# A change to a kernel

A Trainium2 kernel in Tile for eight cores. Each change is traced through the code before it is run; then its result is given, and at the end why.

## The inputs

From the reference program:

~~~python
D_MODEL = 1024
BATCH = 1
SEQ = 256
DEPTH = 1
HEAD_DIM = 64
MOBA_HEADS = 8
MOBA_BLOCK = 256
MOBA_TOPK = 3
MOBA_QCHUNK = 128
MOBA_W = MOBA_HEADS * HEAD_DIM
DIL_GROUPS = ((128, 1), (512, 4), (2048, 16))
DIL_HEADS_PER_GROUP = 4
DIL_HEADS = DIL_HEADS_PER_GROUP * len(DIL_GROUPS)
DIL_W = DIL_HEADS * HEAD_DIM
DIL_OUT_W = DIL_HEADS_PER_GROUP * HEAD_DIM
CONV_WIDTH = 512
CONV_K = 3
N_BRANCH = 3
SPLIT_SIZES = (MOBA_W, MOBA_W, MOBA_W, DIL_W, DIL_W, DIL_W,
               CONV_WIDTH, CONV_WIDTH, CONV_WIDTH, N_BRANCH * D_MODEL)
IN_COLS = sum(SPLIT_SIZES)
D_FF = 2816
FFN_CONV_K = 3
DN_ALPHA = (2 * DEPTH) ** 0.25
DN_BETA = (8 * DEPTH) ** -0.25
LN_EPS = 1e-5
kernel_name = "hybrid_moba_dilated_shortconv_deepnorm"
_drawn_inputs = setup_float32
def setup_float32(seed: int = 0) -> dict:
    key = jax.random.key(0)
    ks = jax.random.split(key, 16)
    nrm = lambda k, shape, sc: jax.random.normal(k, shape, jnp.float32) * sc
    L = DEPTH
    return {
        "x": nrm(ks[0], (BATCH, SEQ, D_MODEL), 1.0),
        "w_in": nrm(ks[1], (L, D_MODEL, IN_COLS), D_MODEL ** -0.5),
        "w_short_conv": nrm(ks[2], (L, CONV_K, CONV_WIDTH), CONV_K ** -0.5),
        "w_moba_proj": nrm(ks[3], (L, MOBA_W, D_MODEL), MOBA_W ** -0.5),
        "w_dil_proj": nrm(ks[4], (L, DIL_OUT_W, D_MODEL), DIL_OUT_W ** -0.5),
        "w_conv_proj": nrm(ks[5], (L, CONV_WIDTH, D_MODEL), CONV_WIDTH ** -0.5),
        "w_mix_out": nrm(ks[6], (L, D_MODEL, D_MODEL), DN_BETA * D_MODEL ** -0.5),
        "ln1_g": 1.0 + nrm(ks[7], (L, D_MODEL), 0.02),
        "ln1_b": nrm(ks[8], (L, D_MODEL), 0.02),
        "w_up": nrm(ks[9], (L, D_MODEL, 2 * D_FF), D_MODEL ** -0.5),
        "w_ffn_conv": nrm(ks[10], (L, FFN_CONV_K, 2 * D_FF), FFN_CONV_K ** -0.5),
        "b_ffn_conv": nrm(ks[11], (L, 2 * D_FF), 0.02),
        "w_down": nrm(ks[12], (L, D_FF, D_MODEL), DN_BETA * D_FF ** -0.5),
        "ln2_g": 1.0 + nrm(ks[13], (L, D_MODEL), 0.02),
        "ln2_b": nrm(ks[14], (L, D_MODEL), 0.02),
    }
def setup_float32(seed=0):
    import zlib
    import numpy as np
    out = dict(_drawn_inputs(seed))
    spreads = {}
    factors = {'ln1_g': 2.75, 'ln1_b': 2.862, 'b_ffn_conv': 7.015, 'ln2_g': 2.738, 'ln2_b': 2.873}
    for name, (base, spread) in spreads.items():
        noise = np.random.default_rng([zlib.crc32(name.encode()), seed]).standard_normal(out[name].shape)
        drawn = base * np.exp(spread * noise) if base else spread * noise
        out[name] = __import__('jax').numpy.asarray(drawn.astype(out[name].dtype))
    for name, factor in factors.items():
        out[name] = (out[name] * factor).astype(out[name].dtype)
    return out
def setup_inputs():
    return {k: jnp.asarray(v).astype(jnp.bfloat16) for k, v in setup_float32(0).items()}
~~~

## The kernel

This version passes the check below.

~~~python
from contextlib import ExitStack
import numpy as np
import ml_dtypes
from concourse import mybir, bass
BF = mybir.dt.bfloat16
F32 = mybir.dt.float32
ACT = mybir.ActivationFunctionType
OP = mybir.AluOpType
AX = mybir.AxisListType
ALPHA = 2.0 ** 0.25
EPS = 1e-5
NEG = -1.0e30
def input_shard_spec():
    return {"w_conv_proj": (None, None, ("core_a", "core_b", "hbm"))}
def _mask_table():
    t = np.zeros((2, 128, 6, 128), np.float32)
    j = np.arange(128)
    for s in range(2):
        q = (2 * j + s)[:, None]
        own = (2 * j + s)[None, :]
        oth = (2 * j + 1 - s)[None, :]
        ok = [
            q >= own,
            q >= oth,
            (q >= own) & (q - own <= 128),
            (q >= oth) & (q - oth <= 128),
            (q >= own) & ((q - own) % 16 == 0),
            (q >= own) & ((q - own) % 4 == 0),
        ]
        for b, m in enumerate(ok):
            t[s, :, b, :] = np.where(m, 0, 1)
    return t.reshape(256, 768).astype(np.uint8)
def kernel(tc, ins, outs):
    nc = tc.nc
    x = ins["x"][0]
    w_in = ins["w_in"][0]
    out = outs[0][0]
    masks_d = nc.inline_tensor(_mask_table(), "mask_table")
    pid = nc.sync.partition_id()
    pida = nc.gpsimd.partition_id()
    pidt = nc.tensor.partition_id()
    with (
        tc.sbuf_pool(name="sb", bufs=1) as sb,
        tc.psum_pool(name="ps", bufs=8) as pp,
        ExitStack() as order,
    ):
        order.enter_context(tc.manual_schedule())
        def bank(dt=F32, n=512):
            return pp.tile([128, n], dt, name="bank", tag="bank")
        wz = sb.tile([128, 512], BF, name="wz")
        nc.vector.memset(wz[:], 0.0)
        def warm(n, wb=None):
            wb = bank() if wb is None else wb
            for _ in range(n):
                nc.tensor.matmul(wb[:], lhsT=wz[:, 0:128], rhs=wz[:], start=True, stop=True)
            return wb
        scr = sb.tile([1, 8], F32, name="scr")
        nc.vector.memset(scr[:], 1.0)
        def table(func):
            nc.scalar.activation(scr[0:1, 4:5], scr[0:1, 0:1], func)
        ident = sb.tile([128, 128], BF, name="ident")
        nc.gpsimd.memset(ident[:], 0.0)
        nc.gpsimd.affine_select(
            out=ident[:], in_=ident[:], pattern=[[-1, 128]], compare_op=OP.not_equal,
            fill=1.0, base=0, channel_multiplier=1,
        )
        xt_tok = sb.tile([128, 2, 1024], BF, name="xt_tok")
        for n in range(2):
            nc.scalar.dma_start(out=xt_tok[:, n, :], in_=x[n * 128:(n + 1) * 128, :])
        table(ACT.Exp)
        why = "pid is in range(8)"
        c5 = (pid >= 5) * (pid < 7)
        off0 = nc.s_assert_within(nc.sync.snap(pid * 512 - c5 * 256), 0, 3584, skip_runtime_bounds_check_because=why)
        off1 = nc.s_assert_within(nc.sync.snap(pid * 512 + 256 + (pid >= 4) * (pid < 5) * 768 - (pid >= 5) * (pid < 6) * 256), 0, 3840, skip_runtime_bounds_check_because=why)
        wA = sb.tile([128, 8, 512], BF, name="wA")
        win_k = w_in.rearrange("(k p) n -> p k n", p=128)
        for ks in (slice(0, 2), slice(2, 4), slice(4, 6), slice(6, 8)):
            for a, off in enumerate((off0, off1)):
                nc.sync.dma_start(out=wA[:, ks, a * 256:a * 256 + 256], in_=win_k[:, ks, bass.ds(off, 256)])
        masks = sb.tile([128, 768], BF, name="masks")
        mask_u8 = sb.tile([128, 768], mybir.dt.uint8, name="mask_u8")
        nc.sync.dma_start(out=mask_u8[:], in_=masks_d[bass.ds((pid % 2) * 128, 128), :])
        wC = sb.tile([128, 8, 3, 64], BF, name="wC")
        for i, base in enumerate((4352, 4864, 3840)):
            nc.sync.dma_start(out=wC[:, :, i, :], in_=win_k[:, :, bass.ds(pid * 64 + base, 64)])
        wG = sb.tile([128, 3, 8, 128], BF, name="wG")
        def load_gate(b, kh):
            ks = slice(kh * 4, kh * 4 + 4)
            nc.sync.dma_start(out=wG[:, b, ks], in_=win_k[:, ks, bass.ds(pid * 128 + 5376 + 1024 * b, 128)])
        wPc = sb.tile([128, 4, 128], BF, name="wPc")
        nc.sync.dma_start(out=wPc[:], in_=ins["w_conv_proj"][0].rearrange("(p g) n -> p g n", g=4))
        wPd = sb.tile([64, 4, 128], BF, name="wPd")
        wPm = sb.tile([128, 4, 128], BF, name="wPm")
        def load_moba(a):
            nc.sync.dma_start(
                out=wPm[a * 64:(a + 1) * 64, :, :],
                in_=ins["w_moba_proj"][0, a * 256:(a + 1) * 256, bass.ds(pid * 128, 128)].rearrange("(h d) n -> d h n", d=64),
            )
        lnp = sb.tile([16, 128], BF, name="lnp")
        fcp = sb.tile([4, 2, 352], BF, name="fcp")
        wsp = sb.tile([3, 64], BF, name="wsp")
        gB = sb.tile([128, 256], BF, name="gB")
        bB = sb.tile([128, 256], BF, name="bB")
        nc.gpsimd.dma_start(out=wsp[:], in_=ins["w_short_conv"][0, :, bass.ds(pida * 64, 64)])
        nc.gpsimd.dma_start(out=fcp[0:3], in_=ins["w_ffn_conv"][0].rearrange("j (g n) -> j g n", g=2)[:, :, bass.ds(pida * 352, 352)])
        nc.gpsimd.dma_start(out=fcp[3:4], in_=ins["b_ffn_conv"].rearrange("o (g n) -> o g n", g=2)[:, :, bass.ds(pida * 352, 352)])
        for i, nm in enumerate(("ln1_g", "ln1_b")):
            nc.gpsimd.dma_start(out=lnp[i * 8:i * 8 + 8, :], in_=ins[nm][0].rearrange("(k p) -> k p", p=128))
        ones = sb.tile([128, 128], BF, name="ones")
        nc.gpsimd.memset(ones[:], 1.0 / 1024)
        one1 = sb.tile([128, 256], BF, name="one1")
        nc.gpsimd.memset(one1[:], 1.0)
        vT = sb.tile([128, 12, 65], BF, name="vT")
        nc.gpsimd.memset(vT[:, :, 64:65], 1.0)
        cc6 = sb.tile([128, 6], F32, name="cc6")
        nc.gpsimd.memset(cc6[:], 0.0)
        uv = sb.tile([96, 258], BF, name="uv")
        nc.gpsimd.memset(uv[:, 0:2], 0.0)
        pc = sb.tile([128, 44], F32, name="pc")
        nc.gpsimd.memset(pc[:, 20:44], 0.0)
        T = lambda name, shape: sb.tile(shape, BF, name=name)
        snd_own = T("snd_own", [128, 4, 2, 128])
        snd_oth = T("snd_oth", [128, 4, 2, 128])
        rcv_own = T("rcv_own", [128, 8, 128])
        rcv_oth = T("rcv_oth", [128, 8, 128])
        ysc = T("ysc", [64, 256])
        yrc = T("yrc", [128, 4, 256])
        ysm = T("ysm", [128, 128])
        yrm = T("yrm", [128, 8, 128])
        ysd = T("ysd", [64, 128])
        yrd = T("yrd", [64, 8, 128])
        msnd = [T(f"msnd{e}", [128, 8, 96 if e == 3 else 64]) for e in range(4)]
        mrcv = [T(f"mrcv{e}", [128, 8, 96 if e == 3 else 64]) for e in range(4)]
        z = [T(f"z{e}", [128, 4, 32]) for e in range(2)]
        xrcv = [T(f"xrcv{e}", [128, 8, 4, 32]) for e in range(2)]
        dsnd = [[T(f"dsnd{h}{b}", [128, 512]) for b in range(2)] for h in range(2)]
        drcv = [T(f"drcv{h}", [128, 8, 128]) for h in range(2)]
        osnd = T("osnd", [128, 256])
        orcv = [T(f"orcv{b}", [128, 1024]) for b in range(2)]
        shared = [t[:] for t in [rcv_own, rcv_oth, yrc, yrm, yrd] + mrcv + xrcv + drcv + orcv]
        n_sems = 5 + 4 + 2 + 4 + 2
        with tc.collective(replica_groups=[list(range(8))], shared_outs=shared, sems=n_sems) as cc:
            state = {"i": 0}
            def send(dst, src, acq, **kw):
                i = state["i"]
                state["i"] += 1
                inc = cc.remote_dma_broadcast_einops(dst, src, remote_sem=cc.sems[i], **kw)
                return lambda: cc.wait_inc(cc.sems[i], inc, acquire=[acq])
            def bcast(dst, src, acq, **kw):
                send(dst, src, acq, **kw)()
            xT = sb.tile([128, 8, 256], BF, name="xT")
            warm(5)
            for n in range(2):
                for kh in range(2):
                    pt = bank(BF, 1024)
                    for k in range(4):
                        nc.tensor.transpose(pt[:, k * 128:(k + 1) * 128], xt_tok[:, n, (kh * 4 + k) * 128:(kh * 4 + k + 1) * 128], ident[:])
                    src = pt[:, 0:512].rearrange("p (k t) -> p k t", k=4)
                    dst = xT[:, kh * 4:kh * 4 + 4, n * 128:(n + 1) * 128]
                    if kh == 0 and n == 1:
                        nc.vector.tensor_copy(dst[:, 0:2], src[:, 0:2])
                        nc.vector.tensor_copy(dst[:, 2:4], src[:, 2:4])
                    elif kh == 0:
                        nc.vector.tensor_copy(dst, src)
                    else:
                        nc.scalar.copy(dst, src)
            nc.vector.tensor_scalar(masks[:], mask_u8[:], NEG, None, OP.mult)
            a_hi = float(np.float32(ml_dtypes.bfloat16(ALPHA)))
            aI = sb.tile([128, 2, 128], BF, name="aI")
            nc.gpsimd.tensor_scalar(aI[:, 0], ident[:], a_hi, None, OP.mult)
            nc.gpsimd.tensor_scalar(aI[:, 1], ident[:], ALPHA - a_hi, None, OP.mult)
            aonf = sb.tile([128, 128], F32, name="aonf")
            nc.gpsimd.memset(aonf[:], ALPHA / 1024)
            grp = sb.tile([128, 128], F32, name="grp")
            nc.gpsimd.memset(grp[:], 0.0)
            for k in range(-3, 4):
                nc.gpsimd.affine_select(
                    out=grp[:], in_=grp[:], pattern=[[-1, 128]], compare_op=OP.not_equal,
                    fill=1.0 / 1024, base=32 * k, channel_multiplier=1,
                )
            eps = sb.tile([128, 1], F32, name="eps")
            nc.gpsimd.memset(eps[:], EPS)
            pidx = nc.s_assert_within(pida, 0, 7, skip_runtime_bounds_check_because=why)
            xo = T("xo", [128, 16, 16])
            nc.gpsimd.tensor_copy(xo[:], xT[:].rearrange("p k (b s t) -> p (k b) s t", b=2, s=8)[:, :, bass.ds(pidx, 1), :].rearrange("p a o t -> p a (o t)"))
            pq = [bank() for _ in range(4)]
            wA_h = wA[:].rearrange("p k (a h d) -> p k a h d", a=2, h=4)
            for k in range(8):
                for m in range(4):
                    for a in range(2):
                        nc.tensor.matmul(pq[m][a * 64:a * 64 + 64, 0:256], lhsT=wA_h[:, k, a, m, :], rhs=xT[:, k, :], start=(k == 0), stop=(k == 7))
            for m in range(4):
                v = pq[m][:, 0:256].rearrange("p (j s) -> p s j", s=2)
                if m % 2 == 0:
                    nc.vector.tensor_copy(snd_own[:, m], v)
                else:
                    nc.scalar.copy(snd_own[:, m], v)
            bcast(rcv_own[:], snd_own[:].rearrange("p h s j -> p (h s) j"), rcv_own[:], rearrange="R p S t -> S p R t")
            for s_ in range(2):
                nc.vector.tensor_copy(snd_oth[:, :, s_, :], snd_own[:, :, 1 - s_, :])
            bcast(rcv_oth[:], snd_oth[:].rearrange("p h s j -> p (h s) j"), rcv_oth[:], rearrange="R p S t -> S p R t")
            nc.vector.memset(wG[:, 1, 0, 0:1], 0.0)
            for b in (1, 0):
                for kh in range(2):
                    load_gate(b, kh)
            load_moba(0)
            load_moba(1)
            nc.sync.dma_start(out=wPd[:], in_=ins["w_dil_proj"][0, :, bass.ds(pid * 128, 128)].rearrange("(h d) n -> d h n", d=64))
            load_gate(2, 0)
            load_gate(2, 1)
            mm = lambda o, l, r, st=False, sp=False: nc.tensor.matmul(o, lhsT=l, rhs=r, start=st, stop=sp)
            lo = lambda t, r: t[0:64, r, :]
            hi = lambda t, r: t[64:128, r, :]
            bl = lambda b: masks[:, b * 128:(b + 1) * 128]
            X, Y, tX, tY, Z = (bank() for _ in range(5))
            mm(X[:, 0:512], ident[:], masks[:, 0:512], st=True)
            mm(Y[:, 0:256], ident[:], masks[:, 0:256], st=True)
            mm(Y[:, 256:384], ident[:], bl(5))
            mm(Z[:, 0:128], ident[:], bl(4), st=True)
            pprm = bank(BF, 1024)
            nc.tensor.transpose(pprm[0:64, 0:3], wsp[:], ident[0:3, 0:3])
            p_ch = bank()
            for k in range(8):
                nc.tensor.matmul(p_ch[:, 0:256], lhsT=wC[:, k, 0:2, :].rearrange("p a d -> p (a d)"), rhs=xT[:, k, :], start=(k == 0), stop=(k == 7))
            nc.scalar.copy(pc[0:64, 0:3], pprm[0:64, 0:3])
            fcol = lambda g, b, j: pc[0:(128 if b < 2 else 96), 20 + (b * 2 + g) * 4 + j:20 + (b * 2 + g) * 4 + j + 1]
            hcs = sb.tile([64, 256], F32, name="hcs")
            nc.scalar.copy(hcs[:], p_ch[64:128, 0:256])
            uc = sb.tile([64, 256], F32, name="uc")
            nc.vector.tensor_tensor(uc[:], p_ch[0:64, 0:256], hcs[:], OP.mult)
            ca = sb.tile([64, 256], F32, name="ca")
            p_b = bank()
            def bgate_mm(ks):
                for k in ks:
                    mm(p_b[k % 2 * 64:k % 2 * 64 + 64, 0:256], wC[:, k, 2, :], xT[:, k, :], st=(k < 2), sp=(k > 5))
            bgate_mm(range(2))
            tW, tZ = bank(), tY[:, 256:384]
            mm(X[:, 0:128], lo(rcv_own, 0), lo(rcv_own, 1))
            mm(Y[:, 0:128], hi(rcv_own, 0), hi(rcv_own, 1))
            mm(X[:, 256:384], lo(rcv_own, 3), lo(rcv_own, 5))
            mm(Y[:, 256:384], hi(rcv_own, 3), hi(rcv_own, 5))
            mm(Z[:, 0:128], lo(rcv_own, 4), lo(rcv_own, 6), sp=True)
            mm(tX[:, 0:128], lo(rcv_own, 1), lo(rcv_own, 0), st=True)
            mm(tY[:, 0:128], hi(rcv_own, 1), hi(rcv_own, 0), st=True)
            mm(X[:, 128:256], lo(rcv_own, 0), lo(rcv_oth, 1))
            mm(X[:, 384:512], lo(rcv_own, 3), lo(rcv_oth, 5), sp=True)
            mm(Y[:, 128:256], hi(rcv_own, 0), hi(rcv_oth, 1), sp=True)
            mm(tX[:, 128:256], lo(rcv_oth, 1), lo(rcv_own, 0))
            mm(tY[:, 128:256], hi(rcv_oth, 1), hi(rcv_own, 0))
            nc.vector.tensor_scalar(ca[:], uc[:], pc[0:64, 0:1], None, OP.mult)
            cj = [sb.tile([64, 256], F32, name=f"cj{j}") for j in range(1, 3)]
            for j in (1, 2):
                nc.gpsimd.memset(cj[j - 1][:, 0:j], 0.0)
                nc.scalar.activation(cj[j - 1][:, j:256], uc[:, 0:256 - j], ACT.Copy, scale=pc[0:64, j:j + 1])
            nc.gpsimd.tensor_tensor(ca[:], ca[:], cj[0][:], OP.add)
            bgate_mm(range(2, 8))
            pbs = [sb.tile([64, 256], F32, name=f"pbs{i}") for i in range(2)]
            for i in range(2):
                nc.scalar.copy(pbs[i][:], p_b[i * 64:i * 64 + 64, 0:256])
            nc.gpsimd.tensor_tensor(pbs[0][:], pbs[0][:], pbs[1][:], OP.add)
            pv = bank(BF, 1024)
            vsrc = [(rcv_own, 2), (rcv_oth, 2), (rcv_own, 4), (rcv_oth, 4), (rcv_own, 6), (rcv_own, 7)]
            vcopy = lambda a, b: nc.scalar.copy(vT[:, a:b, 0:64], pv[:, a * 64:b * 64].rearrange("p (i d) -> p i d", d=64))
            for i, (t, r) in enumerate(vsrc):
                nc.tensor.transpose(pv[:, i * 128:(i + 1) * 128], t[:, r, :], ident[:])
            vcopy(0, 4)
            mx = sb.tile([128, 8], F32, name="mx")
            mk = sb.tile([128, 768], BF, name="mk")
            mkb = lambda b: mk[:, b * 128:(b + 1) * 128]
            shift = lambda a, b, c: nc.vector.tensor_scalar(mk[:, a * 128:b * 128], masks[:, a * 128:b * 128], mx[:, c:c + 1], None, OP.subtract)
            nc.vector.reduce_max(mx[:, 0:1], X[:, 0:256], axis=AX.X)
            shift(0, 2, 0)
            nc.vector.reduce_max(mx[:, 1:2], Y[:, 0:256], axis=AX.X)
            mk1 = sb.tile([128, 256], BF, name="mk1")
            nc.vector.tensor_scalar(mk1[:], masks[:, 0:256], mx[:, 1:2], None, OP.subtract)
            nc.vector.reduce_max(mx[:, 2:3], X[:, 256:512], axis=AX.X)
            nc.vector.reduce_max(mx[:, 3:4], Y[:, 256:384], axis=AX.X)
            nc.vector.reduce_max(mx[:, 4:5], Z[:, 0:128], axis=AX.X)
            nc.vector.scalar_tensor_tensor(mx[:, 5:6], mx[:, 2:3], mx[:, 3:4], mx[:, 4:5], OP.max, OP.max)
            shift(2, 6, 5)
            tg = sb.tile([128, 3, 256], F32, name="tg")
            def gate_mm(pg, b, ks):
                for k in ks:
                    nc.tensor.matmul(pg[:, 0:256], lhsT=wG[:, b, k, :], rhs=xT[:, k, :], start=(k == 0), stop=(k == 7))
            def gate_act(pg, b):
                if b == 1:
                    nc.scalar.activation(tg[:, b, :], pg[:, 0:256], ACT.Tanh, scale=0.5)
                else:
                    nc.scalar.activation(tg[:, b, :].rearrange("p (s j) -> p s j", s=2), pg[:, 0:256].rearrange("p (j s) -> p s j", s=2), ACT.Tanh, scale=0.5)
            pT = sb.tile([128, 8, 128], BF, name="pT")
            f = lambda t: t.rearrange("p a b -> p (a b)")
            for e, (t, k, q) in enumerate(((rcv_own, 5, 3), (rcv_oth, 5, 3), (rcv_own, 6, 4))):
                mm(tW[:, e * 128:(e + 1) * 128], lo(t, k), lo(rcv_own, q), st=(e == 0))
            def exps(i, o):
                for e in range(2):
                    mm(o[:, e * 128:(e + 1) * 128], (mk, mk1)[i][:, e * 128:(e + 1) * 128], ident[:], sp=(e == 1))
                nc.scalar.activation(f(pT[:, 2 * i:2 * i + 2]), o, ACT.Exp, scale=0.125)
            vt = lambda i, a: vT[:, 2 * i + a, :]
            def attend(a):
                mm(po[:, a * 65:a * 65 + 65], pT[:, 2 * a], vt(0, a), st=True)
                mm(po[:, a * 65:a * 65 + 65], pT[:, 2 * a + 1], vt(1, a), sp=True)
            exps(0, tX[:, 0:256])
            exps(1, tY[:, 0:256])
            vcopy(4, 12)
            nc.gpsimd.tensor_tensor(ca[:], ca[:], cj[1][:], OP.add)
            nc.gpsimd.tensor_tensor(ysc[:], ca[:], pbs[0][:], OP.mult)
            got_conv = send(yrc[:], ysc[:], yrc[:], repeat="R (c g) t -> S (R c) g t", sizes={"c": 16, "g": 4})
            po, pg1 = bank(), bank()
            attend(0)
            gate_mm(pg1, 1, range(0, 2))
            attend(1)
            gate_mm(pg1, 1, range(2, 3))
            for e in range(3):
                mm(tW[:, e * 128:(e + 1) * 128], mkb(2 + e), ident[:], sp=(e == 2))
            mm(tZ, hi(rcv_own, 5), hi(rcv_own, 3), st=True)
            mm(tZ, mkb(5), ident[:], sp=True)
            nc.scalar.activation(f(pT[:, 4:7]), tW[:, 0:384], ACT.Exp, scale=0.125)
            nc.scalar.activation(pT[:, 7], tZ, ACT.Exp, scale=0.125)
            rl = sb.tile([128, 4], F32, name="rl")
            yq = sb.tile([128, 3, 64], BF, name="yq")
            pov = po[:, 0:130].rearrange("p (a d) -> p a d", a=2)
            nc.vector.reciprocal(rl[:, 0:2], pov[:, :, 64])
            nc.vector.tensor_tensor(yq[:, 0:2], pov[:, :, 0:64], rl[:, 0:2].unsqueeze(2).to_broadcast([128, 2, 64]), OP.mult)
            gate_mm(pg1, 1, range(3, 5))
            pg0, pyt = bank(), bank(BF, 1024)
            nc.tensor.transpose(pyt[:, 0:128], yq[:, 0:2].rearrange("p a d -> p (a d)"), ident[:])
            nc.vector.tensor_copy(ysm[:], pyt[:, 0:128])
            wM = sb.tile([128, 1024], BF, name="wM")
            nc.vector.memset(wM[0:1, 0:1], 0.0)
            nc.sync.dma_start(out=wM[:], in_=ins["w_mix_out"][0, bass.ds(pid * 128, 128), :])
            got_moba = send(yrm[:], ysm[:], yrm[:], repeat="R p t -> S p R t")
            got_conv()
            gate_mm(pg1, 1, range(5, 7))
            pod = bank()
            vd = [vt(2, 1), vt(3, 1), vt(5, 0), vt(4, 1)]
            for i in range(4):
                mm(pod[:, 0:65], pT[:, 4 + i], vd[i], st=(i == 0), sp=(i == 3))
            gate_mm(pg1, 1, range(7, 8))
            gate_act(pg1, 1)
            gate_mm(pg0, 0, range(0, 2))
            nc.vector.reciprocal(rl[:, 2:3], pod[:, 64:65])
            nc.vector.tensor_scalar(yq[:, 2], pod[:, 0:64], rl[:, 2:3], None, OP.mult)
            pyd = bank(BF, 1024)
            nc.tensor.transpose(pyd[0:64, 0:128], yq[:, 2], ident[:])
            nc.vector.tensor_copy(ysd[:], pyd[0:64, 0:128])
            got_dil = send(yrd[:], ysd[:], yrd[:], repeat="R p t -> S p R t")
            wU = sb.tile([128, 2, 8, 352], BF, name="wU")
            nc.gpsimd.memset(wU[0:1, 0, 0, 0:1], 0.0)
            wup_k = ins["w_up"][0].rearrange("(k p) n -> p k n", p=128)
            def load_up(g, kh):
                ks = slice(kh * 4, kh * 4 + 4)
                nc.sync.dma_start(out=wU[:, g, ks, :], in_=wup_k[:, ks, bass.ds(pid * 352 + 2816 * g, 352)])
            load_up(0, 0)
            load_up(0, 1)
            got_moba()
            got_dil()
            gate_mm(pg0, 0, range(2, 8))
            gate_act(pg0, 0)
            m1 = sb.tile([128, 256], F32, name="m1")
            m2 = sb.tile([128, 256], F32, name="m2")
            mg = [T(f"mg{i}", [128, 256]) for i in range(3)]
            nat = lambda t: t.rearrange("p (j s) -> p s j", s=2)
            par = lambda t: t.rearrange("p (s j) -> p s j", s=2)
            pcv = bank()
            for g in range(4):
                mm(pcv[:, 0:256], wPc[:, g, :], yrc[:, g, :], st=(g == 0), sp=(g == 3))
            nc.vector.scalar_tensor_tensor(m2[:], tg[:, 1, :], 1.0, pcv[:, 0:256], OP.add, OP.mult)
            pg2 = bank()
            gate_mm(pg2, 2, range(4))
            ph = [bank() for _ in range(2)]
            for h in range(2):
                for i in range(2):
                    mm(ph[h][:, 0:128], aI[:, i], xo[:, 8 * h:8 * h + 8, :], st=(i == 0))
            pm = bank()
            for h in range(4):
                mm(pm[:, 0:256], wPm[:, h, :], yrm[:, 2 * h:2 * h + 2, :].rearrange("p s j -> p (s j)"), st=(h == 0), sp=(h == 3))
            nc.vector.scalar_tensor_tensor(nat(m1[:]), par(tg[:, 0, :]), 1.0, par(pm[:, 0:256]), OP.add, OP.mult)
            nc.vector.tensor_tensor(mg[0][:], m2[:], m1[:], OP.add)
            gate_mm(pg2, 2, range(4, 8))
            gate_act(pg2, 2)
            wsum = sb.tile([128, 1], F32, name="wsum")
            wjunk = T("wjunk", [128, 1024])
            nc.scalar.activation(wjunk[:], wM[:], ACT.Copy, scale=1.0 / 1024, accum_out=wsum[:])
            wsb = T("wsb", [128, 128])
            pd = bank()
            for h in range(4):
                mm(pd[:, 0:256], wPd[:, h, :], yrd[:, 2 * h:2 * h + 2, :].rearrange("p s j -> p (s j)"), st=(h == 0), sp=(h == 3))
            nc.vector.scalar_tensor_tensor(nat(mg[1][:]), par(tg[:, 2, :]), 1.0, par(pd[:, 0:256]), OP.add, OP.mult)
            nc.vector.tensor_tensor(mg[2][:], mg[0][:], mg[1][:], OP.add)
            pe0, pe1 = [bank(), bank()], [bank(), bank()]
            pe2, pe3 = bank(), bank()
            pmx = [[t[:, 0:256] for t in pe0], [t[:, 0:256] for t in pe1]] + [[t[:, c * 256:(c + 1) * 256] for c in range(2)] for t in (pe2, pe3)]
            def mix(e, i, st, sp):
                for c in range(2):
                    db = 2 * e + c
                    own = e < 2
                    mm(pmx[e][c], wM[:, db * 128:(db + 1) * 128], mg[i][:], st=(st and (own or c == 0)), sp=(sp and (own or c == 1)))
            for i in range(2):
                for e in range(2):
                    mix(e, i, i == 0, i == 1)
            for e in range(2, 4):
                mix(e, 2, True, True)
            half = lambda t: t.rearrange("p (b s t) -> p b s t", s=8, t=16)
            for e in range(2):
                o = msnd[e][:].rearrange("p s (c b t) -> p c b s t", c=2, t=16)
                nc.vector.tensor_scalar(o[:, 0], half(pmx[e][0]), 0.5, None, OP.mult)
                nc.scalar.activation(o[:, 1], half(pmx[e][1]), ACT.Copy, scale=0.5)
            whole = lambda e: (msnd[e][:, :, 0:64].rearrange("p s (e t) -> p e s t", t=16), (pe2, pe3)[e - 2][:].rearrange("p (e s t) -> p e s t", s=8, t=16))
            nc.vector.tensor_scalar(wsb[:], one1[:, 0:128], wsum[:], None, OP.mult)
            pmean = pe0[1][:, 256:512]
            mm(pmean, wsb[:], mg[2][:], st=True, sp=True)
            nc.scalar.activation(*whole(2), ACT.Copy, scale=0.5)
            nc.vector.tensor_scalar(*whole(3), 0.5, None, OP.mult)
            nc.scalar.activation(msnd[3][:, :, 64:96].rearrange("p s (b t) -> p b s t", t=16), half(pmean), ACT.Copy, scale=0.5)
            got_mix = [send(mrcv[e][:], msnd[e][:], mrcv[e][:], rearrange="R p S t -> S p R t") for e in range(4)]
            nc.gpsimd.memset(wU[0:1, 1, 0, 0:1], 0.0)
            load_up(1, 0)
            load_up(1, 1)
            for t, nm in ((gB, "ln2_g"), (bB, "ln2_b")):
                nc.sync.dma_start(out=t[:], in_=ins[nm][0].rearrange("(q d) -> q d", q=4).unsqueeze(1).to_broadcast([4, 32, 256]))
            for g in got_mix:
                g()
            xs = sb.tile([128, 32], F32, name="xs")
            nc.vector.tensor_reduce(xs[:], xo[:].rearrange("p (k b) t -> p (b t) k", b=2), axis=AX.X, op=OP.add)
            pstm = bank()
            mm(pstm[:, 0:32], aonf[:], xs[:], st=True)
            pprm = bank(BF, 1024)
            nc.tensor.transpose(pprm[:, 4:20], lnp[:], ident[0:16, 0:16])
            for g in range(2):
                for b in range(3):
                    n = 128 if b < 2 else 96
                    c = 20 + (b * 2 + g) * 4
                    nc.tensor.transpose(pprm[0:n, c:c + 4], fcp[:, g, b * 128:b * 128 + n], ident[0:4, 0:4])
            nc.scalar.copy(pc[:, 4:36], pprm[:, 4:36])
            nc.scalar.copy(pc[0:96, 36:44], pprm[0:96, 36:44])
            lb = sb.tile([128, 8], BF, name="lb")
            nc.scalar.copy(lb[:], pprm[:, 12:20])
            table(ACT.Sqrt)
            pccs = []
            def ccol(g):
                pccs.append(bank())
                pcc = pccs[g]
                for b in range(3):
                    n = 128 if b < 2 else 96
                    for k in range(8):
                        i = b * 2 + g
                        mm(pcc[0:n, i:i + 1], wU[:, g, k, b * 128:b * 128 + n], lb[:, k:k + 1], st=(k == 0), sp=(k == 7))
                    if g == 0:
                        warm(1, wbank)
            warm(2)
            hq = [T(f"hq{i}", [128, 4, 32]) for i in range(2)]
            for e in range(4):
                for r in range(8):
                    mm(ph[e // 2][:, e % 2 * 64:e % 2 * 64 + 64], ident[:], mrcv[e][:, r, 0:64], sp=(e % 2 == 1 and r == 7))
            for r in range(8):
                mm(pstm[:, 0:32], ident[:], mrcv[3][:, r, 64:96], sp=(r == 7))
            pst = bank()
            hv = [ph[h][:, 0:128].rearrange("p (b t) -> p b t", b=4) for h in range(2)]
            for h in range(2):
                nc.scalar.activation(hq[h][:], hv[h], ACT.Square)
                for b in range(4):
                    mm(pst[:, 0:32], ones[:], hq[h][:, b], st=(h + b == 0), sp=(h == 1 and b == 3))
            wbank = bank()
            ccol(0)
            warm(3, wbank)
            small = lambda n: sb.tile([128, 32], F32, name=n)
            mean, msq, var, sd, rs = (small(n) for n in ("mean", "msq", "var", "sd", "rs"))
            bt = lambda a, n=8: a.unsqueeze(1).to_broadcast([128, n, 32])
            bk = lambda c, n=8: pc[:, c:c + n].unsqueeze(2).to_broadcast([128, n, 32])
            t1 = [sb.tile([128, 4, 32], F32, name=f"t1{h}") for h in range(2)]
            center = lambda h: nc.vector.tensor_tensor(t1[h][:], hv[h], bt(mean[:], 4), OP.subtract)
            gain = lambda h: nc.vector.tensor_tensor(t1[h][:], t1[h][:], bk(4 + 4 * h, 4), OP.mult)
            nc.vector.tensor_copy(mean[:], pstm[:, 0:32])
            nc.vector.tensor_tensor(msq[:], mean[:], mean[:], OP.mult)
            center(0)
            nc.vector.scalar_tensor_tensor(var[:], pst[:, 0:32], EPS, msq[:], OP.add, OP.subtract)
            nc.scalar.activation(sd[:], var[:], ACT.Sqrt)
            table(ACT.Silu)
            center(1)
            gain(0)
            gain(1)
            nc.vector.reciprocal(rs[:], sd[:])
            for half in range(2):
                nc.vector.tensor_tensor(z[half][:], t1[half][:], bt(rs[:], 4), OP.mult)
                bcast(xrcv[half][:].rearrange("p r b t -> p r (b t)"), z[half][:].rearrange("p b t -> p (b t)"), xrcv[half][:], repeat="R p t -> S p R t")
            wD = sb.tile([128, 3, 1024], BF, name="wD")
            nc.gpsimd.memset(wD[0:1, 0, 0:1], 0.0)
            for b in range(3):
                n = 128 if b < 2 else 96
                nc.sync.dma_start(out=wD[0:n, b, :], in_=ins["w_down"][0, bass.ds(pid * 352 + 128 * b, n), :])
            xb = T("xb", [128, 8, 32])
            for half in range(2):
                nc.gpsimd.tensor_tensor(
                    xb[:, 4 * half:4 * half + 4].rearrange("p k (t b) -> p k b t", b=2),
                    z[half][:].rearrange("p k (b t) -> p k b t", b=2),
                    pc[:, 12 + 4 * half:16 + 4 * half].unsqueeze(2).unsqueeze(3).to_broadcast([128, 4, 2, 16]), OP.add,
                )
            pus = [bank() for _ in range(6)]
            def ccopy(g):
                nc.scalar.copy(cc6[:, 0:4].rearrange("p (b g) -> p g b", g=2)[:, g], pccs[g][:, 0:4].rearrange("p (b g) -> p g b", g=2)[:, g])
                nc.scalar.copy(cc6[0:96, 4 + g:5 + g], pccs[g][0:96, 4 + g:5 + g])
                for i in range(g, 5, 2):
                    n = 128 if i < 4 else 96
                    nc.scalar.activation(pus[i][0:n, 0:2], cc6[0:n, i:i + 1].to_broadcast([n, 2]), ACT.Copy, scale=-1.0)
            ccopy(0)
            ccol(1)
            ccopy(1)
            pf = pc[:, 20:44].rearrange("p (i j) -> p i j", j=4)
            bias6 = sb.tile([128, 6], F32, name="bias6")
            nc.gpsimd.tensor_tensor(bias6[:], pf[:, :, 0], pf[:, :, 1], OP.add)
            nc.gpsimd.tensor_tensor(bias6[:], bias6[:], pf[:, :, 2], OP.add)
            nc.gpsimd.tensor_tensor(bias6[:], bias6[:], cc6[:], OP.mult)
            nc.gpsimd.tensor_tensor(bias6[:], bias6[:], pf[:, :, 3], OP.add)
            dgv = T("dgv", [96, 3, 96])
            for j in range(3):
                nc.vector.tensor_scalar(dgv[:, j], ident[0:96, 0:96], fcol(1, 2, j), None, OP.mult)
            actT = [T(f"actT{b}", [128, 256]) for b in range(3)]
            pdn = None
            wDv = wD[:].rearrange("p b (q h d) -> p b h q d", q=4, h=2)
            def down(b):
                n = 128 if b < 2 else 96
                for i in range(4):
                    h, tb = i // 2, i % 2
                    mm(pdn[i][:], actT[b][0:n, tb * 128:(tb + 1) * 128], wDv[0:n, b, h], st=(b == 0), sp=(b == 2))
            def up(b, g, c0, ks=range(8)):
                n = 128 if b < 2 else 96
                pu = pus[b * 2 + g]
                for k in ks:
                    rhs = xrcv[k // 4][:, :, k % 4, :].rearrange("p r (b t) -> p b r t", b=2)
                    mm(pu[0:n, c0:c0 + 256], wU[:, g, k, b * 128:b * 128 + n], rhs, st=(k == 0), sp=(k == 7))
            acc = {}
            def tap(b, g, j):
                n = 128 if b < 2 else 96
                pu = pus[b * 2 + g]
                if j == 0:
                    acc[b, g] = sb.tile([128, 256], F32, name=f"acc{b}{g}")
                a = acc[b, g][0:n]
                if j == 0:
                    nc.scalar.activation(a, pu[0:n, 2:258], ACT.Identity, bias=bias6[0:n, b * 2 + g:b * 2 + g + 1], scale=fcol(g, b, 0))
                else:
                    nc.vector.scalar_tensor_tensor(a, pu[0:n, 2 - j:258 - j], fcol(g, b, j), a, OP.mult, OP.add)
            sg = [sb.tile([128, 256], F32, name=f"sg{b}") for b in range(3)]
            def silu(b):
                n = 128 if b < 2 else 96
                nc.scalar.activation(sg[b][0:n], acc[b, 0][0:n], ACT.Silu)
            def glu(b):
                nc.vector.tensor_tensor(actT[b][:], sg[b][:], acc[b, 1][:], OP.mult)
            for g in range(2):
                up(0, g, 2, range(4))
            for b in range(2):
                up(b, 0, 2, range(4, 8) if b == 0 else range(8))
                tap(b, 0, 0)
                tap(b, 0, 1)
                if b == 1:
                    glu(0)
                tap(b, 0, 2)
                up(b, 1, 2, range(4, 8) if b == 0 else range(8))
                tap(b, 1, 0)
                silu(b)
                tap(b, 1, 1)
                tap(b, 1, 2)
            up(2, 0, 2)
            tap(2, 0, 0)
            tap(2, 0, 1)
            glu(1)
            tap(2, 0, 2)
            pdn = [bank() for _ in range(4)]
            up(2, 1, 0)
            down(0)
            nc.scalar.activation(uv[:, 2:258], pus[5][0:96, 0:256], ACT.Identity, bias=cc6[0:96, 5:6])
            silu(2)
            pvv = bank()
            for j in range(3):
                mm(pvv[0:96, 0:256], dgv[:, j], uv[:, 2 - j:258 - j], st=(j == 0), sp=(j == 2))
            down(1)
            nc.vector.scalar_tensor_tensor(actT[2][0:96], pvv[0:96, 0:256], fcol(1, 2, 3), sg[2][0:96], OP.add, OP.mult)
            down(2)
            order.close()
            E = mybir.EngineType
            order.enter_context(tc.manual_schedule(engines={E.PE, E.Activation, E.DVE, E.SP}))
            for i in range(4):
                h, tb = i // 2, i % 2
                if tb == 0:
                    nc.vector.tensor_copy(dsnd[h][tb][:], pdn[i][:])
                else:
                    nc.scalar.copy(dsnd[h][tb][:], pdn[i][:])
                inc = cc.remote_dma_broadcast_einops(
                    drcv[h][tb::2], dsnd[h][tb][:], remote_sem=cc.sems[state["i"]],
                    rearrange="R (S t) (q d) -> S (q t) R d", sizes={"q": 4, "t": 16},
                )
                state["i"] += 1
                if tb == 0:
                    tc.add_to_no_dep_group(f"down{h}", cc.last_trigger.ins)
                else:
                    tc.declare_no_dep(cc.last_trigger.ins, group=f"down{h}", reason="disjoint partitions")
                    for e in (2, 1):
                        cc.wait_inc(cc.sems[state["i"] - e], inc, acquire=[drcv[h][:]])
            table(ACT.Sqrt)
            pz = [bank() for _ in range(3)]
            spans = ((0, 0, 128), (1, 0, 64), (1, 64, 64))
            for j, (hf, c0, n) in enumerate(spans):
                for q in range(4):
                    for i in range(2):
                        mm(pz[j][q * 32:(q + 1) * 32, 0:n], xb[:, 2 * q + hf, :], aI[:, i, c0:c0 + n], st=(i == 0))
            warm(5)
            s12 = sb.tile([128, 3, 2], F32, name="s12")
            junk = sb.tile([128, 256], BF, name="junk")
            hz = sb.tile([128, 256], F32, name="hz")
            p2 = bank()
            cols = [slice(hf * 128 + c0, hf * 128 + c0 + n) for hf, c0, n in spans]
            for j, (hf, c0, n) in enumerate(spans):
                for r in range(8):
                    mm(pz[j][:, 0:n], ident[:], drcv[hf][:, r, c0:c0 + n], sp=(r == 7))
            total = lambda j: nc.vector.tensor_scalar(hz[:, cols[j]], pz[j][:, 0:spans[j][2]], 1.0, None, OP.mult, OP.add, accum_out=s12[:, j, 0:1])
            square = lambda j, src: nc.scalar.activation(junk[:, cols[j]], src, ACT.Square, accum_out=s12[:, j, 1:2])
            total(0)
            square(0, hz[:, cols[0]])
            total(1)
            square(2, pz[2][:, 0:64])
            square(1, hz[:, cols[1]])
            total(2)
            for j in range(3):
                mm(p2[:, 0:2], grp[:], s12[:, j, :], st=(j == 0), sp=(j == 2))
            nv = sb.tile([128, 4], F32, name="nv")
            nc.vector.tensor_scalar(nv[:, 0:1], p2[:, 0:1], p2[:, 0:1], p2[:, 1:2], OP.mult, OP.subtract)
            nc.scalar.activation(nv[:, 1:2], nv[:, 0:1], ACT.Sqrt, bias=eps[:], scale=-1.0)
            t2 = sb.tile([128, 256], F32, name="t2")
            nc.vector.scalar_tensor_tensor(t2[:], hz[:], p2[:, 0:1], gB[:], OP.subtract, OP.mult)
            nc.vector.reciprocal(nv[:, 2:3], nv[:, 1:2])
            nc.vector.scalar_tensor_tensor(osnd[:], t2[:], nv[:, 2:3], bB[:], OP.mult, OP.add)
            for b in range(2):
                bcast(orcv[b][:], osnd[b::2], orcv[b][:], repeat="R (q t) d -> S (R t) (q d)", sizes={"q": 4, "t": 16})
        for b in range(2):
            eng = nc.sync if b == 0 else nc.scalar
            eng.dma_start(out=out[b * 128:(b + 1) * 128, :], in_=orcv[b][:])
~~~

## The check

Each version is built for the chip and then run in the instruction-level simulator with its race detector on. The run must end, and the outputs must be finite and agree with the reference within bounds. A version can fail by a data race, a semaphore race, a deadlock, NaN or inf, wrong values, a read of memory that it has not written, or a refusal by the build. The simulator fills memory that was never written with NaN and refuses most reads of bytes that still belong to an earlier tile. Tile gives a tile its slot at its first write; tiles of one tag take their slots in the order in which the code first writes them, while other ready work may be reordered; a deadlock over slots is found when the kernel is built. The race detector takes semaphore waits and drains, with what follows from them, as order. Queue order serves between TensorE's matmuls and transposes, except in the row-tile case below; on another engine it does not order a compute instruction's write after an earlier compute instruction's read, whatever the distance. It also counts as data races, when nothing orders them, two engines on one PSUM bank and 32-partition quadrant, reads included; two matmuls from different row tiles of one tiling mode into one bank and quadrant; and two Pool instructions in which different Q7 cores both read or both write the same 16 partitions, the cores being counted from each operand's start partition. A wait on an engine's compute instruction covers its earlier compute instructions. Most reads of SBUF or PSUM bytes last written under another tensor's name are refused, padding included.

## Change 1, to the kernel above

~~~diff
--- before.py
+++ after.py
@@ -129,8 +129,8 @@
         yrm = T("yrm", [128, 8, 128])
         ysd = T("ysd", [64, 128])
         yrd = T("yrd", [64, 8, 128])
-        msnd = [T(f"msnd{e}", [128, 8, 96 if e == 3 else 64]) for e in range(4)]
-        mrcv = [T(f"mrcv{e}", [128, 8, 96 if e == 3 else 64]) for e in range(4)]
+        msnd = [T(f"msnd{e}", [128, 8, 64]) for e in range(4)]
+        mrcv = [T(f"mrcv{e}", [128, 8, 64]) for e in range(4)]
         z = [T(f"z{e}", [128, 4, 32]) for e in range(2)]
         xrcv = [T(f"xrcv{e}", [128, 8, 4, 32]) for e in range(2)]
         dsnd = [[T(f"dsnd{h}{b}", [128, 512]) for b in range(2)] for h in range(2)]
@@ -171,6 +171,8 @@
             nc.gpsimd.tensor_scalar(aI[:, 1], ident[:], ALPHA - a_hi, None, OP.mult)
             aonf = sb.tile([128, 128], F32, name="aonf")
             nc.gpsimd.memset(aonf[:], ALPHA / 1024)
+            grp32 = sb.tile([128, 128], F32, name="grp32")
+            nc.gpsimd.memset(grp32[:], 1.0 / 32)
             grp = sb.tile([128, 128], F32, name="grp")
             nc.gpsimd.memset(grp[:], 0.0)
             for k in range(-3, 4):
@@ -306,10 +308,11 @@
             nc.gpsimd.tensor_tensor(ysc[:], ca[:], pbs[0][:], OP.mult)
             got_conv = send(yrc[:], ysc[:], yrc[:], repeat="R (c g) t -> S (R c) g t", sizes={"c": 16, "g": 4})
             po, pg1 = bank(), bank()
+            gate_mm(pg1, 1, range(0, 4))
             attend(0)
-            gate_mm(pg1, 1, range(0, 2))
+            gate_mm(pg1, 1, range(4, 5))
             attend(1)
-            gate_mm(pg1, 1, range(2, 3))
+            gate_mm(pg1, 1, range(5, 7))
             for e in range(3):
                 mm(tW[:, e * 128:(e + 1) * 128], mkb(2 + e), ident[:], sp=(e == 2))
             mm(tZ, hi(rcv_own, 5), hi(rcv_own, 3), st=True)
@@ -321,7 +324,6 @@
             pov = po[:, 0:130].rearrange("p (a d) -> p a d", a=2)
             nc.vector.reciprocal(rl[:, 0:2], pov[:, :, 64])
             nc.vector.tensor_tensor(yq[:, 0:2], pov[:, :, 0:64], rl[:, 0:2].unsqueeze(2).to_broadcast([128, 2, 64]), OP.mult)
-            gate_mm(pg1, 1, range(3, 5))
             pg0, pyt = bank(), bank(BF, 1024)
             nc.tensor.transpose(pyt[:, 0:128], yq[:, 0:2].rearrange("p a d -> p (a d)"), ident[:])
             nc.vector.tensor_copy(ysm[:], pyt[:, 0:128])
@@ -330,14 +332,14 @@
             nc.sync.dma_start(out=wM[:], in_=ins["w_mix_out"][0, bass.ds(pid * 128, 128), :])
             got_moba = send(yrm[:], ysm[:], yrm[:], repeat="R p t -> S p R t")
             got_conv()
-            gate_mm(pg1, 1, range(5, 7))
+            gate_mm(pg1, 1, range(7, 8))
+            gate_act(pg1, 1)
+            gate_mm(pg0, 0, range(0, 2))
             pod = bank()
             vd = [vt(2, 1), vt(3, 1), vt(5, 0), vt(4, 1)]
             for i in range(4):
                 mm(pod[:, 0:65], pT[:, 4 + i], vd[i], st=(i == 0), sp=(i == 3))
-            gate_mm(pg1, 1, range(7, 8))
-            gate_act(pg1, 1)
-            gate_mm(pg0, 0, range(0, 2))
+            gate_mm(pg0, 0, range(2, 6))
             nc.vector.reciprocal(rl[:, 2:3], pod[:, 64:65])
             nc.vector.tensor_scalar(yq[:, 2], pod[:, 0:64], rl[:, 2:3], None, OP.mult)
             pyd = bank(BF, 1024)
@@ -354,34 +356,33 @@
             load_up(0, 1)
             got_moba()
             got_dil()
-            gate_mm(pg0, 0, range(2, 8))
+            gate_mm(pg0, 0, range(6, 8))
             gate_act(pg0, 0)
+            pg2 = bank()
+            gate_mm(pg2, 2, range(4))
             m1 = sb.tile([128, 256], F32, name="m1")
             m2 = sb.tile([128, 256], F32, name="m2")
             mg = [T(f"mg{i}", [128, 256]) for i in range(3)]
             nat = lambda t: t.rearrange("p (j s) -> p s j", s=2)
             par = lambda t: t.rearrange("p (s j) -> p s j", s=2)
+            ph = [bank() for _ in range(2)]
+            for h in range(2):
+                for i in range(2):
+                    mm(ph[h][:, 0:128], aI[:, i], xo[:, 8 * h:8 * h + 8, :], st=(i == 0))
             pcv = bank()
             for g in range(4):
                 mm(pcv[:, 0:256], wPc[:, g, :], yrc[:, g, :], st=(g == 0), sp=(g == 3))
             nc.vector.scalar_tensor_tensor(m2[:], tg[:, 1, :], 1.0, pcv[:, 0:256], OP.add, OP.mult)
-            pg2 = bank()
-            gate_mm(pg2, 2, range(4))
-            ph = [bank() for _ in range(2)]
-            for h in range(2):
-                for i in range(2):
-                    mm(ph[h][:, 0:128], aI[:, i], xo[:, 8 * h:8 * h + 8, :], st=(i == 0))
+            xs = sb.tile([128, 32], F32, name="xs")
+            nc.vector.tensor_reduce(xs[:], xo[:].rearrange("p (k b) t -> p (b t) k", b=2), axis=AX.X, op=OP.add)
+            gate_mm(pg2, 2, range(4, 8))
+            gate_act(pg2, 2)
             pm = bank()
             for h in range(4):
                 mm(pm[:, 0:256], wPm[:, h, :], yrm[:, 2 * h:2 * h + 2, :].rearrange("p s j -> p (s j)"), st=(h == 0), sp=(h == 3))
             nc.vector.scalar_tensor_tensor(nat(m1[:]), par(tg[:, 0, :]), 1.0, par(pm[:, 0:256]), OP.add, OP.mult)
             nc.vector.tensor_tensor(mg[0][:], m2[:], m1[:], OP.add)
-            gate_mm(pg2, 2, range(4, 8))
-            gate_act(pg2, 2)
-            wsum = sb.tile([128, 1], F32, name="wsum")
-            wjunk = T("wjunk", [128, 1024])
-            nc.scalar.activation(wjunk[:], wM[:], ACT.Copy, scale=1.0 / 1024, accum_out=wsum[:])
-            wsb = T("wsb", [128, 128])
+            table(ACT.Sqrt)
             pd = bank()
             for h in range(4):
                 mm(pd[:, 0:256], wPd[:, h, :], yrd[:, 2 * h:2 * h + 2, :].rearrange("p s j -> p (s j)"), st=(h == 0), sp=(h == 3))
@@ -406,12 +407,8 @@
                 nc.vector.tensor_scalar(o[:, 0], half(pmx[e][0]), 0.5, None, OP.mult)
                 nc.scalar.activation(o[:, 1], half(pmx[e][1]), ACT.Copy, scale=0.5)
             whole = lambda e: (msnd[e][:, :, 0:64].rearrange("p s (e t) -> p e s t", t=16), (pe2, pe3)[e - 2][:].rearrange("p (e s t) -> p e s t", s=8, t=16))
-            nc.vector.tensor_scalar(wsb[:], one1[:, 0:128], wsum[:], None, OP.mult)
-            pmean = pe0[1][:, 256:512]
-            mm(pmean, wsb[:], mg[2][:], st=True, sp=True)
             nc.scalar.activation(*whole(2), ACT.Copy, scale=0.5)
             nc.vector.tensor_scalar(*whole(3), 0.5, None, OP.mult)
-            nc.scalar.activation(msnd[3][:, :, 64:96].rearrange("p s (b t) -> p b s t", t=16), half(pmean), ACT.Copy, scale=0.5)
             got_mix = [send(mrcv[e][:], msnd[e][:], mrcv[e][:], rearrange="R p S t -> S p R t") for e in range(4)]
             nc.gpsimd.memset(wU[0:1, 1, 0, 0:1], 0.0)
             load_up(1, 0)
@@ -420,9 +417,7 @@
                 nc.sync.dma_start(out=t[:], in_=ins[nm][0].rearrange("(q d) -> q d", q=4).unsqueeze(1).to_broadcast([4, 32, 256]))
             for g in got_mix:
                 g()
-            xs = sb.tile([128, 32], F32, name="xs")
-            nc.vector.tensor_reduce(xs[:], xo[:].rearrange("p (k b) t -> p (b t) k", b=2), axis=AX.X, op=OP.add)
-            pstm = bank()
+            pstm, pstq = bank(), bank()
             mm(pstm[:, 0:32], aonf[:], xs[:], st=True)
             pprm = bank(BF, 1024)
             nc.tensor.transpose(pprm[:, 4:20], lnp[:], ident[0:16, 0:16])
@@ -435,7 +430,6 @@
             nc.scalar.copy(pc[0:96, 36:44], pprm[0:96, 36:44])
             lb = sb.tile([128, 8], BF, name="lb")
             nc.scalar.copy(lb[:], pprm[:, 12:20])
-            table(ACT.Sqrt)
             pccs = []
             def ccol(g):
                 pccs.append(bank())
@@ -451,9 +445,10 @@
             hq = [T(f"hq{i}", [128, 4, 32]) for i in range(2)]
             for e in range(4):
                 for r in range(8):
-                    mm(ph[e // 2][:, e % 2 * 64:e % 2 * 64 + 64], ident[:], mrcv[e][:, r, 0:64], sp=(e % 2 == 1 and r == 7))
-            for r in range(8):
-                mm(pstm[:, 0:32], ident[:], mrcv[3][:, r, 64:96], sp=(r == 7))
+                    mm(ph[e // 2][:, e % 2 * 64:e % 2 * 64 + 64], ident[:], mrcv[e][:, r, :], sp=(e % 2 == 1 and r == 7))
+                for r in range(8):
+                    q = r % 4
+                    mm(pstq[q * 32:q * 32 + 32, 0:64], ones[:, 0:32], mrcv[e][:, r, :], st=(e == 0 and r < 4), sp=(e == 3 and r > 3))
             pst = bank()
             hv = [ph[h][:, 0:128].rearrange("p (b t) -> p b t", b=4) for h in range(2)]
             for h in range(2):
@@ -464,12 +459,14 @@
             ccol(0)
             warm(3, wbank)
             small = lambda n: sb.tile([128, 32], F32, name=n)
-            mean, msq, var, sd, rs = (small(n) for n in ("mean", "msq", "var", "sd", "rs"))
+            mean, msq, var, sd, rs, sq = (small(n) for n in ("mean", "msq", "var", "sd", "rs", "sq"))
             bt = lambda a, n=8: a.unsqueeze(1).to_broadcast([128, n, 32])
             bk = lambda c, n=8: pc[:, c:c + n].unsqueeze(2).to_broadcast([128, n, 32])
             t1 = [sb.tile([128, 4, 32], F32, name=f"t1{h}") for h in range(2)]
             center = lambda h: nc.vector.tensor_tensor(t1[h][:], hv[h], bt(mean[:], 4), OP.subtract)
             gain = lambda h: nc.vector.tensor_tensor(t1[h][:], t1[h][:], bk(4 + 4 * h, 4), OP.mult)
+            nc.vector.tensor_reduce(sq[:], pstq[:, 0:64].rearrange("p (a t) -> p t a", a=2), axis=AX.X, op=OP.add)
+            mm(pstm[:, 0:32], grp32[:], sq[:], sp=True)
             nc.vector.tensor_copy(mean[:], pstm[:, 0:32])
             nc.vector.tensor_tensor(msq[:], mean[:], mean[:], OP.mult)
             center(0)
~~~

### Trace

1. The hunks, in order.
- `msnd[3]`, `mrcv[3]`: 96 columns become 64.
- New F32 tile `grp32` [128,128], Pool memset to 1/32.
- The `pg1` matmuls are split 0-4, 4-5, 5-7 around `attend`. The old 3-5 piece goes.
- `pg1` k=7 and `gate_act(pg1, 1)`, with `pg0` k=0-1, come before `pod`. `pg0` 2-6 follows `pod`.
- `pg0` 6-8 is late. `pg2` k=0-3, the `ph` seeds and `xs` move up. `gate_act(pg2, 2)` precedes `pm`. `wsum`, `wjunk` and `wsb` go, and `table(ACT.Sqrt)` comes here.
- The `pmean` matmul and its copy into `msnd[3][:, :, 64:96]` go.
- A new bank `pstq` appears. The old Sqrt table line goes.
- The matmuls of `mrcv[3][:, r, 64:96]` go. 32 matmuls into `pstq` quadrants come.
- `sq` joins the `small` tiles, with a reduce of `pstq` and a closing matmul into `pstm`.

2. Message width. Does anything still touch columns 64 to 95? `whole(3)` writes `msnd[3][:, :, 0:64]`, now the entire tile, and the accumulation reads `mrcv[e][:, r, :]`, 64 columns for an output 64 wide. The send for e=3 has the shape of e=0 to 2. Semaphore indices follow `state["i"]`, and the number and order of sends are unchanged, as are the four waits in `for g in got_mix`. No unwritten column remains.

3. K ranges. `pg1`: 0-3, 4, 5-6, 7. `pg0`: 0-1, 2-5, 6-7. `pg2`: 0-3, 4-7. Each covers eight k once, with start at k=0 and stop at k=7 in its own bank. Each `gate_act` is written after k=7. `po` and `pod` are other banks, so their starts clear nothing of `pg1` or `pg0`.

4. Could the earlier `pg1` work block `attend`? It needs `wG[:, 1]` and `xT`. The gate loads are issued on SP long before, after the memset on `wG[:, 1, 0, 0:1]`, and depend on nothing after this point. `pg1` takes its slot before `po` now. Live then: `tW`, `tY` (holding `tZ`) and at most `tX`, `pv`; `X`, `Y`, `Z` were last read by the `reduce_max` lines written earlier. That fits in 8.

5. Slots in the middle. `pyt`, `pg0`, `pod`, `pyd` are first written with `pg1` dying at its tanh; fewer than 8. Then `pg2`, `ph[0]`, `ph[1]`, `pcv`, `pm`, `pd`: six. `pcv` is released by the `m2` line, `pg2` by its tanh, `pm` by `m1`, `pd` by `mg[1]`, all written before the `mix` loop. The six `pe` banks plus two `ph` make exactly 8, and no release is written after the first write that needs it.

6. Slots in the first norm, with one more bank: is there a cycle? After the `msnd` copies the `pe` banks are free. Live in turn: `ph` x2, `pstm`, `pprm` (freed by the three Activation copies), the bank of `warm(2)` (freed by itself), `pstq`, `pst`, `pccs[0]`, `wbank`. Even counting the freed `warm` bank, that is 8, and in fact 7 at most. `pstq` frees at the `sq` reduce, `pstm` at the `mean` copy, `pst` at `var`, `ph` at `center(1)`, all before `pus[0]` is written in `ccopy(0)`. No cycle.

7. `pstq` by hand. e=0, r=0: q=0, partitions 0-31, start. r=1, 2, 3: partitions 32, 64, 96, start each. r=4: q=0 again, no start, accumulates. e=2, r=5: q=1, accumulates. e=3, r=4..7: stop for each quadrant. The Trainium skill's PSUM page says a `first_mm` clears the bank only over the quadrants it writes, and that groups in different quadrants are independent, so the four starts do not disturb one another. Are these four concurrent writers a collision? They all use K=128 rows from partition 0, hence one row tile and four column tiles; the same page allows different column tiles on disjoint partitions of one bank. `lhsT` is [128,32], giving 32 output partitions, and starts 0/32/64/96 match column tiles. The `ph` matmuls between use other banks.

8. Arithmetic. Each row of quadrant q holds the sum over p, e and r in {q, q+4} of `mrcv`/1024, columns being (c, b, t). For e<2 the sender uses `(c b t)`; for e>1 it uses `(e t)` over a bank laid out as c, b, s, t, the same order. The reduce `p (a t) -> p t a` with a=2 folds c and leaves 32 tokens. `grp32` then sums 128 rows: 32 equal rows per quadrant, times 1/32, over four quadrants. That gives the sum over all 8 senders and 8 blocks, already scaled 1/1024 and by the 0.5 in `msnd`. `aonf` times `xs` adds the ALPHA part in the same (b t) token order. The mean is complete, and it is taken from the very rounded values `ph` receives.

9. `pstm` accumulation. Its start is the `aonf` matmul; the next writer is `mm(pstm[:, 0:32], grp32[:], sq[:], sp=True)`, without start, so it adds where the bits were set. The old eight writers with the old stop are gone, and the new one stops the group. The `mean` copy follows in program order. Both operands are F32, as for `aonf` and `xs`. Can PE and DVE wait on each other? PE waits for `sq`; DVE waits for `pstq`, complete before `ccol(0)` in the PE stream. No.

10. New or moved producers. `grp32` is memset on Pool over 128 partitions from partition 0, so each core keeps its own 16. `xs` reads `xo`, written far earlier. `sq` is F32 and fully written before the matmul. `pstq[:, 0:64]` is written in all four quadrants. Only DVE reads PSUM here, one input, unit-sized elements. SBUF shrinks: `wjunk` alone gave back 2048 bytes, `grp32` takes 512.

11. Sqrt table moved ahead of the mix copies. Between it and the real Sqrt come only Copy and Square; the Trainium skill's ScalarE page puts cheap functions in every set, and a pass of the back end adds needed loads anyway. `gate_act(pg2, 2)` is written before it. Values do not change.

12. Weighing. The riskiest access is the four-quadrant accumulation in `pstq`, closed by `st=(e == 0 and r < 4)` over disjoint column tiles. The next is the split `pstm` group, closed by the single `sp=True` matmul before `mean`. No fault was followed to a failure, so the forecast is a pass.

Verdict before the run: it passes the check (chance of passing: 90 in 100).

### Result

The version passed the check.

## Why change 1 passed

A near version was refused by the build:

~~~text
AssertionError: tensor_scalar on nc.gpsimd: accum_out (TensorScalarCacheReduce) is a Vector-engine-only form (neuron-cc: NCC_IBIR766); use nc.vector.tensor_scalar
~~~

From that version to this one (the hunks that bear on the fault; 2 others are left out):

~~~diff
--- before.py
+++ after.py
@@ -172,4 +172,6 @@
             aonf = sb.tile([128, 128], F32, name="aonf")
             nc.gpsimd.memset(aonf[:], ALPHA / 1024)
+            grp32 = sb.tile([128, 128], F32, name="grp32")
+            nc.gpsimd.memset(grp32[:], 1.0 / 32)
             grp = sb.tile([128, 128], F32, name="grp")
             nc.gpsimd.memset(grp[:], 0.0)
@@ -381,9 +383,5 @@
             nc.vector.scalar_tensor_tensor(nat(m1[:]), par(tg[:, 0, :]), 1.0, par(pm[:, 0:256]), OP.add, OP.mult)
             nc.vector.tensor_tensor(mg[0][:], m2[:], m1[:], OP.add)
-            wsum = sb.tile([128, 1], F32, name="wsum")
-            wjunk = T("wjunk", [128, 1024])
             table(ACT.Sqrt)
-            nc.gpsimd.tensor_scalar(wjunk[:], wM[:], 1.0 / 1024, None, OP.mult, OP.add, accum_out=wsum[:])
-            wsb = T("wsb", [128, 128])
             pd = bank()
             for h in range(4):
@@ -410,10 +408,6 @@
                 nc.scalar.activation(o[:, 1], half(pmx[e][1]), ACT.Copy, scale=0.5)
             whole = lambda e: (msnd[e][:, :, 0:64].rearrange("p s (e t) -> p e s t", t=16), (pe2, pe3)[e - 2][:].rearrange("p (e s t) -> p e s t", s=8, t=16))
-            nc.vector.tensor_scalar(wsb[:], one1[:, 0:128], wsum[:], None, OP.mult)
-            pmean = pe0[1][:, 256:512]
-            mm(pmean, wsb[:], mg[2][:], st=True, sp=True)
             nc.scalar.activation(*whole(2), ACT.Copy, scale=0.5)
             nc.vector.tensor_scalar(*whole(3), 0.5, None, OP.mult)
-            nc.scalar.activation(msnd[3][:, :, 64:96].rearrange("p s (b t) -> p b s t", t=16), half(pmean), ACT.Copy, scale=0.5)
             got_mix = [send(mrcv[e][:], msnd[e][:], mrcv[e][:], rearrange="R p S t -> S p R t") for e in range(4)]
             nc.gpsimd.memset(wU[0:1, 1, 0, 0:1], 0.0)
@@ -424,5 +418,5 @@
             for g in got_mix:
                 g()
-            pstm = bank()
+            pstm, pstq = bank(), bank()
             mm(pstm[:, 0:32], aonf[:], xs[:], st=True)
             pprm = bank(BF, 1024)
@@ -452,7 +446,8 @@
             for e in range(4):
                 for r in range(8):
-                    mm(ph[e // 2][:, e % 2 * 64:e % 2 * 64 + 64], ident[:], mrcv[e][:, r, 0:64], sp=(e % 2 == 1 and r == 7))
-            for r in range(8):
-                mm(pstm[:, 0:32], ident[:], mrcv[3][:, r, 64:96], sp=(r == 7))
+                    mm(ph[e // 2][:, e % 2 * 64:e % 2 * 64 + 64], ident[:], mrcv[e][:, r, :], sp=(e % 2 == 1 and r == 7))
+                for r in range(8):
+                    q = r % 4
+                    mm(pstq[q * 32:q * 32 + 32, 0:64], ones[:, 0:32], mrcv[e][:, r, :], st=(e == 0 and r < 4), sp=(e == 3 and r > 3))
             pst = bank()
             hv = [ph[h][:, 0:128].rearrange("p (b t) -> p b t", b=4) for h in range(2)]
@@ -471,4 +466,6 @@
             center = lambda h: nc.vector.tensor_tensor(t1[h][:], hv[h], bt(mean[:], 4), OP.subtract)
             gain = lambda h: nc.vector.tensor_tensor(t1[h][:], t1[h][:], bk(4 + 4 * h, 4), OP.mult)
+            nc.vector.tensor_reduce(sq[:], pstq[:, 0:64].rearrange("p (a t) -> p t a", a=2), axis=AX.X, op=OP.add)
+            mm(pstm[:, 0:32], grp32[:], sq[:], sp=True)
             nc.vector.tensor_copy(mean[:], pstm[:, 0:32])
             nc.vector.tensor_tensor(msq[:], mean[:], mean[:], OP.mult)
~~~

The most delicate place is the row mean, rebuilt from the received partial products. Four accumulation groups share the bank `pstq`, one per 32-partition quadrant. `st=(e == 0 and r < 4)` starts each quadrant once and `sp=(e == 3 and r > 3)` stops it. The Trainium skill's PSUM page says a `first_mm` clears bits only over the quadrants written, so no start erases another's sum. Then `mm(pstm[:, 0:32], grp32[:], sq[:], sp=True)` adds to the `aonf` matmul's result, weighting each quadrant's 32 equal rows by 1/32.

This replaces the weight-sum route. The near version still had it, with `nc.gpsimd.tensor_scalar(wjunk[:], wM[:], 1.0 / 1024, None, OP.mult, OP.add, accum_out=wsum[:])`. The message names exactly that form: `tensor_scalar` on `nc.gpsimd` with `accum_out` is Vector-engine-only. The rule comes from the message, and its text says neuron-cc refuses it too. Deleting the line, with `wsb`, `pmean` and their copy, removes the refused instruction. The kernel before the change formed `wsum` on ScalarE through `nc.scalar.activation(..., accum_out=wsum[:])`; the skill's ScalarE page gives ACTIVATE an accumulator output, so it never met the rule. The two `tensor_scalar` calls left on Pool, for `aI`, have no `accum_out`.

The trace in hindsight. Steps 7 to 9 decided it: 4 × 8 = 32 matmuls, eight per quadrant, one start and one stop each; the reduce folds c, `grp32` restores the scale, and `pstm` keeps one start. Step 6 recounts too: nine names, less `pprm`, is eight, and less the `warm(2)` bank, seven. Step 1 recorded that `wsum` and `wjunk` go, but no step asked which engines may take `accum_out`; the version needed no answer, since the route is deleted. The pass settles, for the simulator's detector, that the four column tiles in one bank do not conflict, and that the outputs, which rest on this mean, agree with the reference within bounds. The chip run is not run.

To carry over. When a reduction moves between engines or is replaced, check that the engine accepts the exact form, `accum_out` included; when partial sums share a PSUM bank, count starts and stops per quadrant.
